# A change to a kernel

A Trainium2 kernel in raw Bass. Each change is traced through the code before it is run; then its result is given, and at the end why.

## The inputs

From the reference program:

~~~python
D_MODEL = 1024
BATCH = 1
SEQ = 512
DEPTH = 1
HEAD_DIM = 64
ATT_GROUPS = ((128, 1), (512, 4), (2048, 16))
HEADS_PER_GROUP = 4
N_ATT_HEADS = HEADS_PER_GROUP * len(ATT_GROUPS)
ATT_WIDTH = N_ATT_HEADS * HEAD_DIM
ATT_MERGED = HEADS_PER_GROUP * HEAD_DIM
BLK = 128
POOL_WINDOWS = (2, 4, 8, 16)
POOL_GROUP_WIDTH = 3 * D_MODEL // 16
POOL_WIDTH = POOL_GROUP_WIDTH * len(POOL_WINDOWS)
D_FF = 4 * D_MODEL
N_IN = 3 * ATT_WIDTH + POOL_WIDTH + 2 * D_MODEL
NORM_EPS = 1e-6
ALIBI_MAX_BIAS = 8.0
RET_W = 3 * D_MODEL // 8
RET_HEADS = RET_W // HEAD_DIM
HGRN_W = 3 * D_MODEL // 8
HGRN_HEADS = HGRN_W // HEAD_DIM
HGRN_DK = HEAD_DIM
GLA_W = D_MODEL // 4
GLA_HEADS = GLA_W // HEAD_DIM
GLA_DK = HEAD_DIM // 2
GLA_QK = GLA_HEADS * GLA_DK
GLA_GATE_RANK = 16
GLA_TAU = 16.0
D_MIX = RET_W + HGRN_W + GLA_W
CHUNK = 64
ROPE_BASE = 10000.0
EPS = 1e-6
F_MIN = 1e-30
N_GROUPS = 4
EXPERTS_PER_GROUP = 8
N_EXPERTS = N_GROUPS * EXPERTS_PER_GROUP
TOP_K_INNER = 2
N_MOD = 6
def setup_inputs(seed=0):
    out = dict(first_inputs(seed))
    for name, value in second_inputs(seed + 1).items():
        if name != "x":
            out[name + "_2"] = value
    return out
def setup_inputs(seed=0):
    import zlib
    import numpy as np
    out = dict(_drawn_inputs(seed))
    spreads = {}
    factors = {'norm_mix_g': 3.695,
     'norm_mlp_g': 2.948,
     'norm_mix_2': 6.343,
     'norm_ffn_2': 4.684,
     'ret_norm_2': 8.0,
     'hgrn_norm_2': 8.0,
     'gla_ba_2': 7.512,
     'gla_norm_2': 8.0,
     'router_group_b_2': 35.589,
     'router_expert_b_2': 22.605,
     'norm_final_2': 8.824}
    for name, (base, spread) in spreads.items():
        noise = np.random.default_rng([zlib.crc32(name.encode()), seed]).standard_normal(out[name].shape)
        drawn = base * np.exp(spread * noise) if base else spread * noise
        out[name] = jnp.asarray(drawn.astype(out[name].dtype))
    for name, factor in factors.items():
        out[name] = (out[name] * factor).astype(out[name].dtype)
    return out
~~~

## The kernel

This version passes the check below. Parts that the changes do not touch are left out, as marked.

~~~python
import numpy as np
import concourse.bass as bass
from concourse import mybir
from contextlib import ExitStack
F32 = mybir.dt.float32
F32R = mybir.dt.float32r
I32 = mybir.dt.int32
U32 = mybir.dt.uint32
ACT = mybir.ActivationFunctionType
ALU = mybir.AluOpType
AX = mybir.AxisListType
P = 128
S = 512
D = 1024
NC = S // P
# ... lines 16 to 19 left out
A0 = 0
# ... lines 21 to 33 left out
N_EXP = 32
N_GROUP, PER_GROUP = 4, 8
N_LOG = N_GROUP + N_EXP
BLOCK = 64
# ... lines 38 to 42 left out
OVER_AT = 16
# ... lines 44 to 49 left out
NEG = -1.0e30
# ... lines 51 to 57 left out
HALF = D // 2
KP = 6
def build(nc, t):
    ctx = ExitStack()
    with ctx:
# ... lines 63 to 79 left out
        EXP = sb("experts", [P, RING - 2, E_UNIT])
        X = sb("x", [P, NC, D])
        IDN = sb("ident", [P, P])
        COLS = sb("cols", [P, 72])
        SS = sb("sumsq", [P, 8])
# ... lines 85 to 90 left out
        PS = ctx.enter_context(nc.psum_tensor("ps", [P, 8, 512], F32))
        def ar(off, n, rows=P):
            return AR[0:rows, off:off + n]
# ... lines 94 to 135 left out
        EXPF = EXP[:, :, :].rearrange("p x n -> p (x n)")
        SCORES = [EXPF[:, 16384:18944], EXPF[:, 18944:21504], ar(8192, 2560)]
        MASK = EXPF[:, 21504:22528].bitcast(U32).rearrange("p (l s) -> p l s", l=8)
        OB = ar(19968, 512)
        DT = EXPF[:, 22528:24576].rearrange("p (b h s) -> p b h s", b=2, h=2)
        RET = [EXPF[:, 13824:16384], ar(17408, 2560)]
        GT = EXPF[:, 10752:12288].rearrange("p (a s) -> p a s", a=3)
        TOT = EXPF[:, 28672:30720].rearrange("p (a s) -> p a s", a=4)
        SQT = ar(20480, 512)
        RD = SS[:, 0:8]
# ... lines 146 to 148 left out
        IDXG, IDXS = ar(13080, 52).bitcast(U32), ar(13132, 52).bitcast(U32)
# ... lines 150 to 153 left out
        ROW_F = ar(13312, 1024)
# ... lines 155 to 159 left out
        H2 = EXPF[:, 16384:20480].rearrange("p (c n) -> p c n", c=NC)
        XTR = EXPF[:, 20480:22528].rearrange("p (b k n) -> p b k n", b=2, k=KD)
        JHOT, BHOT = ar(18432, 512).rearrange("p (x j) -> p x j", x=8), ar(18944, 512).rearrange("p (x a e) -> p x a e", x=8, a=2)
        ECMP = ar(18432, 20 * N_EXP, 1).rearrange("p (b e) -> p b e", b=20)
        NBC = ar(19072, 224).rearrange("p (e n) -> p e n", e=N_EXP)
# ... lines 165 to 176 left out
        OHS, POS = ar(20240, 160).rearrange("p (c e) -> p c e", e=N_EXP), ar(20400, 160).rearrange("p (c e) -> p c e", e=N_EXP)
# ... lines 178 to 184 left out
        SLOTS = [ar(0, E_UNIT), ar(E_UNIT, E_UNIT)] + [EXP[:, x, :] for x in range(RING - 2)]
        XG = ar(14336, 1536).rearrange("p (b n) -> p b n", b=3)
        XT = ar(15872, 1024).rearrange("p (b n) -> p b n", b=2)
        YB = ar(16896, 1024).rearrange("p (b n) -> p b n", b=2)
        SGM, HR = ar(17920, 128), ar(18048, 128)
# ... lines 190 to 195 stand in the diff
        hi_ready, lo_ready, unit_done = sem("hi_ready"), sem("lo_ready"), sem("unit_done")
        const_in = sem("const_in")
        stored = sem("stored")
        dve_link, pool_link = sem("dve_link"), sem("pool_link")
# ... lines 200 to 213 left out
        norm_sq, norm_rs, norm_xn, norm_tr, norm_ft, norm_hi, norm_lo = [
            sem("norm_" + x) for x in ("sq", "rstd", "scaled", "transposed", "gained", "hi", "lo")]
        def squares(act, j, added, count):
            def square(c):
# ... lines 218 to 221 left out
                act.activation(XN[:, c, :], X[:, c, :], ACT.Square, scale=D ** -0.5, accum_out=SS[:, c:c + 1]).then_inc(norm_sq, 1)
            def root(c):
                act.wait_ge(norm_sq, NC * j + c + 1)
                act.activation(SS[:, 4 + c:5 + c], SS[:, c:c + 1], ACT.Sqrt, bias=COLS[:, 58:59]).then_inc(norm_rs, 1)
# ... lines 226 to 238 left out
        def norm_act(act, j, gain=None, tiles=range(KD)):
            for k in tiles:
                act.wait_ge(norm_tr, KD * j + k + 1)
                src = PS[:, norm_bank(j, k), :]
                if gain is not None:
                    act.activation(UH[:, k, :], src, ACT.Copy, scale=COLS[:, gain + k:gain + k + 1]).then_inc(norm_hi, 1)
                else:
                    act.activation(UH[:, k, :], src, ACT.Identity, scale=MODC[:, 8 + k:9 + k], bias=MODC[:, k:k + 1]).then_inc(norm_hi, 1)
        RS_MIX = 3 * NC
        def norm_pe_chunks(pe, j):
            for c in range(NC):
                pe.wait_ge(norm_xn, NC * j + c + 1)
                for k in range(KD):
# ... lines 252 to 254 left out
                    for x in range(c + 1) if late else (c,):
                        last = pe.transpose(PS[:, norm_bank(j, k), x * P:(x + 1) * P], XN[:, x, k * P:(k + 1) * P], IDN[:, :])
                    if c == NC - 1:
                        last.then_inc(norm_tr, 1)
        def chunk_tr(pe, c):
            pe.wait_ge(norm_xn, NC * 2 + c + 1)
            for k in range(4):
                last = pe.transpose(PS[:, 4 + k, c * P:(c + 1) * P], XN[:, c, k * P:(k + 1) * P], IDN[:, :])
                if c == NC - 1:
                    last.then_inc(norm_tr, 1)
        def tile_tr(pe, k):
            for c in range(NC):
                last = pe.transpose(PS[:, k - 4, c * P:(c + 1) * P], XN[:, c, k * P:(k + 1) * P], IDN[:, :])
            last.then_inc(norm_tr, 1)
        def norm_scale(dve, link, j, chunks):
            for c in chunks:
                dve.wait_ge(norm_rs, NC * j + c + 1)
                link(dve.reciprocal(SS[:, 4 + c:5 + c], SS[:, 4 + c:5 + c]))
                dve.tensor_scalar(XN[:, c, :], X[:, c, :], SS[:, 4 + c:5 + c], None, ALU.mult).then_inc(norm_xn, 1)
        def norm_dve(dve, j, gain=None, tiles=range(KD)):
            for k in tiles:
                dve.wait_ge(norm_hi, KD * j + k + 1)
                src, hi = PS[:, norm_bank(j, k), :], UH[:, k, :].bitcast(F32)
                if gain is not None:
                    dve.scalar_tensor_tensor(UL[:, k, :], src, COLS[:, gain + k:gain + k + 1], hi, ALU.mult, ALU.subtract).then_inc(norm_lo, 1)
# ... lines 280 to 312 left out
        def tokens(pe, slot, src, ks, bank, chunk, start, stop):
# ... lines 314 to 356 left out
        moe_in, wr, logits = [sem(x) for x in ("moe_in", "router_weights", "logits")]
        xr_tr, xr_a, xr_d, h2_d = [sem(x) for x in ("router_x_transposed", "router_x_first", "router_x_last", "h2_scaled")]
        rt_arg, rt_exp = sem("route_arg"), sem("route_exp")
        route_mm, jb_d, route_d, idx_d = [sem("route_" + x) for x in ("mm", "onehots", "experts", "idx")]
        hd_out, xg_in = sem("h2_out"), [sem(f"x_in{x}") for x in range(3)]
        xt_tr, xt_cp, ht_tr, ht_cp = sem("x_transposed"), sem("x_copied"), sem("h_transposed"), sem("h_copied")
        m_sig, m_hid, y_cp = [sem("expert_" + x) for x in ("sig", "hid", "y")]
# ... lines 364 to 367 left out
        xg_zero = sem("x_zeroed")
        over_step, over_x, over_y, over_in = [sem("overflow_" + x) for x in ("steps", "x_in", "y_out", "weights_in")]
        gu_late = [d_in[1], const_in, pos_in, gm_in, mask_in, mrow_out, late_in]
        y_out, chunk_in = [sem("y_out0"), sem("y_out1")], [sem(f"chunk_in{c}") for c in range(NC)]
        fin_x, fin_d = sem("final_x"), sem("final_done")
# ... lines 373 to 424 left out
        def _(sp):
            sp.dma_start(X[:, 0, :], t["x"][:, 0, :]).then_inc(chunk_in[0], 16)
            sp.dma_start(COLS[:, :], t["cols"]).then_inc(const_in, 16)
            sp.dma_start(X[:, 2, :], t["x"][:, 2, :]).then_inc(chunk_in[2], 16)
            sp.dma_start(IDN[:, :], t["ident"]).then_inc(const_in, 16)
# ... lines 430 to 432 left out
            sp.dma_start(BIAS, t["bias"]).then_inc(late_in, 16)
# ... lines 434 to 451 left out
            for n in range(H0, K0):
# ... lines 453 to 457 left out
                elif n == H0 + 3:
# ... lines 459 to 470 left out
            def expert_part(b, part, signal):
                w = slice(UNIT * part, UNIT * part + UNIT)
# ... lines 473 to 477 left out
            sp.dma_start(GMB, t["mod_row"][0, 0:D].partition_broadcast(P)).then_inc(gm_in, 16)
# ... lines 479 to 489 left out
            def expert_weights(b):
                slot, e = place(b) % RING, t["w_exp"][b, :, :]
                before = place(b) - RING
                if before == OVER_AT:
                    sp.wait_ge(over_step, STEPS * n + 10)
                    before = None
                elif before > OVER_AT:
# ... lines 497 to 499 left out
                for part, signal in enumerate((gu_in, gu_late)):
                    w = slice(UNIT * part, UNIT * part + UNIT)
# ... lines 502 to 505 left out
            sp.dma_start(WR, t["w_router"]).then_inc(moe_in, 16)
            sp.dma_start(ROUTE, t["route_consts"]).then_inc(moe_in, 16)
            sp.dma_start(B_LOG, t["b_router"].partition_broadcast(P)).then_inc(moe_in, 16)
            sp.dma_start(IOTA, t["iota"]).then_inc(moe_in, 16)
            for h in range(2):
                sp.dma_start(GH[64 * h:64 * h + 64, :], t["mod_row"][0, D + HALF * h:D + HALF * h + HALF].partition_broadcast(64)).then_inc(moe_in, 16)
            sp.dma_start(ROW_F, t["norm_final_2"].partition_broadcast(P)).then_inc(moe_in, 16)
# ... lines 513 to 535 left out
            for b in range(RING, OVER_AT):
                expert_weights(b)
            sp.wait_ge(route_d, 1)
            n = sp.value_load(NRI, min_val=1, max_val=OVER)
            with sp.Fori(0, n) as j:
                e = sp.value_load(EBI[0:1, bass.ds(j, 1)], min_val=0, max_val=N_EXP - 1)
                sp.wait_ge(over_step, STEPS * j + 10)
# ... lines 543 to 560 stand in the diff
            if n >= 2:
                act.wait_ge(att_o, n - 1)
            act.activation(PTB[:, n % 2, 0:nb, :], PS[:, 2:4, :].rearrange("p b (c n) -> p (b c) n", c=4)[:, 0:nb, :],
                           ACT.Copy).then_inc(att_p, 1)
        def pair_out(act, n):
# ... lines 566 to 575 left out
        def _(act):
            for c in (1, 3):
                act.dma_start(X[:, c, :], t["x"][:, c, :]).then_inc(chunk_in[c], 16)
            act.wait_ge(xg_zero, 1)
            act.activation(SS[:, 7:8], SS[:, 6:7], ACT.Sqrt)
            squares(act, 0, None, 0)
# ... lines 582 to 592 stand in the diff
                split_hi(act, 0, n // 2, n % 2)
                act.wait_ge(unit_done, n + 1)
                j, b = n - B0, 2 * (n % 2)
                if j % 3 == 0:
                    act.activation(QK[:, 2 * j:2 * j + 2, :], PS[:, b:b + 2, :], ACT.Copy).then_inc(z_out, 1)
# ... lines 598 to 609 left out
            for a in range(KP):
                act.wait_ge(mix_mm, 1) if a < 3 else act.wait_ge(unit_done, E0)
                act.activation(VH[:, a, :], PS[:, a, :], ACT.Copy, scale=COLS[:, 8 + a:9 + a]).then_inc(mix_out, 1)
# ... lines 613 to 619 left out
            for n, (g, q, cs) in enumerate(steps):
                act.wait_ge(att_m, n + 1)
                for c in cs:
                    for hh in range(2):
                        col = st_col(g, q, hh)
                        e = scored(n, hh, c, 0 if c else 1, 2)
                        act.activation(e, e, ACT.Exp, bias=ST[:, c, col:col + 1], accum_out=ST[:, c, col + 4:col + 5]).then_inc(att_e, 1)
# ... lines 627 to 663 left out
            act.activation(CA[:, :], COLS[:, 24:32], ACT.Sigmoid).then_inc(c_act, 1)
# ... lines 665 to 684 left out
            def between_square(c):
                act.wait_ge(mo_add, 29 + c)
                act.activation(XN[:, c, :], X[:, c, :], ACT.Square, scale=D ** -0.5, accum_out=SS[:, c:c + 1]).then_inc(br_sq, 1)
                act.wait_ge(br_sq, c + 1)
                act.activation(SS[:, 4 + c:5 + c], SS[:, c:c + 1], ACT.Sqrt, bias=COLS[:, 58:59]).then_inc(br_rs, 1)
            def mix_square(c):
                act.wait_ge(x2_d, c + 1)
                act.activation(XN[:, c, :], X[:, c, :], ACT.Square, scale=D ** -0.5, accum_out=SS[:, c:c + 1]).then_inc(norm_sq, 1)
                act.wait_ge(norm_sq, NC * 2 + c + 1)
                act.activation(SS[:, 4 + c:5 + c], SS[:, c:c + 1], ACT.Sqrt, bias=COLS[:, 58:59]).then_inc(norm_rs, 1)
# ... lines 695 to 710 left out
            for n in range(H0, I0):
                if n > H0:
                    split_hi(act, 0, n // 2, n % 2)
                if n == H0 + 1:
# ... lines 715 to 717 left out
                    act.activation(SINS, TRG[:, 2, :], ACT.Sin, scale=COLS[:, 53:54]).then_inc(trig, 1)
                    act.activation(COS, TRG[:, 3, :], ACT.Sin).then_inc(trig, 1)
                if n % 2:
                    h = (n - H0) // 2
                    act.wait_ge(unit_done, n + 1)
                    for c in (0, 2):
                        act.activation(V2[:, c:c + 2, HALF * h:HALF * h + HALF], PS[:, 4 * (1 - h) + c:4 * (1 - h) + c + 2, :], ACT.Copy).then_inc(z2_out, 1)
# ... lines 725 to 736 left out
            for n in range(J0 + 3, J0 + 6):
# ... lines 738 to 746 left out
                act.activation(HK[:, j, :], PS[:, 2 * (n % 2) + 1, :], ACT.Sigmoid, scale=-1.0).then_inc(hsig, 1)
# ... lines 748 to 750 left out
            act.activation(GQ, PS[:, 0, :], ACT.Copy, scale=float(np.float32(32.0 ** -0.5))).then_inc(z2_out, 1)
# ... lines 752 to 759 left out
            act.activation(GT[:, 0, :], PS[:, 7, :], ACT.Identity, bias=COLS[:, 51:52]).then_inc(ga_f, 1)
# ... lines 761 to 763 left out
            act.activation(GT[:, 1, :], GT[:, 1, :], ACT.Exp, scale=-1.0).then_inc(ga_f, 1)
            act.wait_ge(ga_f, 3)
            act.activation(GT[:, 1, :], GT[:, 1, :], ACT.Ln, bias=1.0).then_inc(ga_f, 1)
            act.wait_ge(ga_f, 5)
            act.activation(GF, GT[:, 2, :], ACT.Exp, scale=1.0 / 16.0).then_inc(ga_f, 1)
            def evict(i):
# ... lines 770 to 773 left out
                act.activation(SQT, PS[:, 6, :], ACT.Square).then_inc(hn_sq, 1)
            def root(i):
                act.wait_ge(hn_mm, 2 * i + 1)
                act.activation(RD, PS[:, 7, 0:S:64], ACT.Sqrt, bias=COLS[:, 58:59]).then_inc(hn_rt, 1)
# ... lines 778 to 811 left out
            def x_first(c):
                act.wait_ge(xr_tr, c + 1)
# ... lines 814 to 816 left out
            def square(c):
                act.wait_ge(wo2_add, 5 + c)
                act.activation(H2[:, c, :], X[:, c, :], ACT.Square, scale=D ** -0.5, accum_out=SS[:, c:c + 1]).then_inc(norm_sq, 1)
            def h2_row(c):
                act.wait_ge(norm_rs, RS_MIX + 2 * c + 2)
                act.activation(H2[:, c, :], X[:, c, :], ACT.Copy, scale=SS[:, 4 + c:5 + c]).then_inc(h2_d, 1)
# ... lines 823 to 844 left out
            for b in range(OVER_AT):
                gate(b, b % 2)
            act.wait_ge(route_d, 1)
            n = act.value_load(NRI, min_val=1, max_val=OVER)
            with act.Fori(0, n) as j:
                act.wait_ge(over_step, STEPS * j + (STEPS + 4))
                act.activation(SGM, PS[:, 1, 0:P], ACT.Sigmoid).then_inc(over_step, 1)
# ... lines 852 to 859 stand in the diff
            dve.wait_ge(const_in, 16 * NCONST)
            norm_scale(dve, link, 0, range(NC))
            dve.wait_ge(hi_ready, 1)
            dve.tensor_tensor(WL[:, 0, :], RAW[:, 0, :], WH[:, 0, :].bitcast(F32), ALU.subtract).then_inc(lo_ready, 1)
            norm_dve(dve, 0, 0)
            for n in range(A0, B0):
# ... lines 866 to 869 left out
            for n in range(C0, D0):
                split_lo(dve, 0, n // 2, n % 2)
                if n == C0:
                    dve.wait_ge(pooled, 1)
                    for a, r0, r1, g in pieces:
# ... lines 875 to 880 stand in the diff
                dve.wait_ge(mix_out, a + 1)
                dve.scalar_tensor_tensor(VL[:, a, :], PS[:, a, :], COLS[:, 8 + a:9 + a], VH[:, a, :].bitcast(F32),
                                         ALU.mult, ALU.subtract).then_inc(mixed_lo, 1)
            dve.wait_ge(late_in, 16 * NLATE)
            link.inc(dve.memset(SBUFS[:, 0, 0:4:2, 0:P], NEG))
            link(dve.memset(ST, 0.0))
            for n, (g, q, cs) in enumerate(steps):
# ... lines 888 to 890 left out
                if g == 0:
# ... lines 892 to 897 left out
                    else:
                        for hh in range(2):
                            last = dve.scalar_tensor_tensor(sums[:, hh, :, :], PS[:, hh, :].rearrange("p (c k) -> p c k", c=2), 0.125,
                                                            tab[:, hh, :].unsqueeze(1).broadcast_to([P, 2, 256]), ALU.mult, ALU.add)
                            link.inc(last)
                        link.wait()
                else:
# ... lines 905 to 907 left out
                    for hh in range(2):
                        last = dve.scalar_tensor_tensor(sums[:, hh, :, :], PS[:, hh, :].rearrange("p (c k) -> p c k", c=4), 0.125,
                                                        tab[:, hh, :].unsqueeze(1).broadcast_to([P, NC, P]), ALU.mult, ALU.add)
# ... lines 911 to 913 left out
                dve.tensor_reduce(ST[:, cs[0]:cs[-1] + 1, col:col + 2].rearrange("p c h -> p h c"), sums, AX.X, ALU.max,
# ... lines 915 to 928 left out
            link(dve.tensor_reduce(TOP, minus_max.rearrange("p c g h -> p c h g"), AX.X, ALU.min))
            dve.tensor_tensor(WT, TOP.unsqueeze(2).broadcast_to(every), minus_max, ALU.subtract).then_inc(stat, 1)
            dve.wait_ge(stat, 6)
            link(dve.tensor_tensor(SUMW, WT, sums, ALU.mult))
            link(dve.tensor_reduce(NORM, SUMW.rearrange("p c g h -> p c h g"), AX.X, ALU.add))
            link(dve.reciprocal(NORM, NORM))
            dve.tensor_tensor(WT, WT, NORM.unsqueeze(2).broadcast_to(every), ALU.mult).then_inc(stat, 1)
# ... lines 936 to 954 left out
            def att_gate(j):
# ... lines 956 to 960 left out
                both = slice(2 * j, 2 * j + 2)
# ... lines 962 to 1003 left out
            dve.tensor_tensor(CA[:, :], CA[:, :], COLS[:, 24:32], ALU.mult).then_inc(c_act, 1)
# ... lines 1005 to 1009 left out
            def between_scale(c):
                dve.wait_ge(br_rs, c + 1)
                link(dve.reciprocal(SS[:, 4 + c:5 + c], SS[:, 4 + c:5 + c]))
                dve.scalar_tensor_tensor(X[:, c, :], X[:, c, :], SS[:, 4 + c:5 + c], NFB, ALU.mult, ALU.mult).then_inc(x2_d, 1)
# ... lines 1014 to 1058 left out
            dve.scalar_tensor_tensor(MODC[:, 8:16], PS[:, 0, 8:16], 1.0, COLS[:, 43:51], ALU.add, ALU.mult).then_inc(modf_d, 1)
# ... lines 1060 to 1115 left out
            def head_root(i):
                dve.wait_ge(hn_rt, i + 1)
                dve.reciprocal(RD, RD).then_inc(hn_d, 1)
# ... lines 1119 to 1123 left out
            def retention(j):
# ... lines 1125 to 1129 left out
                dve.tensor_tensor(near, PS[:, 0:2, :].rearrange("p h (c s) -> p h c s", c=4), decay[:, :, 0:P].unsqueeze(2).broadcast_to([P, 2, 4, P]), ALU.mult).then_inc(ret_a, 1)
# ... lines 1131 to 1185 left out
            def gated_out(x):
# ... lines 1187 to 1193 left out
                dve.tensor_tensor(TMPK[:, x % 2, :], PS[:, x, :], GMB[:, HALF * h:HALF * h + HALF], ALU.mult).then_inc(wo2_t, 1)
# ... lines 1195 to 1198 left out
            def x_last(c):
                dve.wait_ge(xr_tr, c + 1)
# ... lines 1201 to 1203 left out
            def router_weights():
                A, B = MODF[:, 8:16], MODF[:, 0:8]
                dve.wait_ge(moe_in, 112)
# ... lines 1207 to 1209 left out
                dve.tensor_tensor(WRA, WR, A.unsqueeze(2).broadcast_to([P, KD, N_LOG]), ALU.mult).then_inc(wr, 1)
                link(dve.tensor_tensor(WRB, WR, B.unsqueeze(2).broadcast_to([P, KD, N_LOG]), ALU.mult))
                dve.tensor_reduce(BWR, WRB.rearrange("p k n -> p n k"), AX.X, ALU.add).then_inc(wr, 1)
            def choose(c0):
                cs = slice(c0, c0 + 2)
                for c in range(c0, c0 + 2):
                    dve.wait_ge(norm_rs, RS_MIX + 2 * c + 2)
# ... lines 1217 to 1226 left out
                dve.tensor_tensor(RS[:, 0:4, cs].rearrange("p g c -> p c g"), GPAD[:, cs, 0:4], GTOP[:, cs, 0:1].broadcast_to([P, 2, 4]), ALU.subtract).then_inc(rt_arg, 1)
# ... lines 1228 to 1244 left out
                dve.tensor_tensor(OHS[:, cs, :], chosen[:, cs, 0, :], chosen[:, cs, 1, :], ALU.add).then_inc(jb_d, 1)
# ... lines 1246 to 1268 left out
            link.inc(dve.tensor_tensor(BHOT, OH.unsqueeze(2).broadcast_to([P, 8, 2, N_EXP]), TOKC.unsqueeze(3).broadcast_to([P, 8, 2, N_EXP]), ALU.mult))
            dve.wait_ge(route_mm, 1)
            pos = PS[:, 1, 0:160].rearrange("p (c e) -> p c e", e=N_EXP)
            link(dve.tensor_tensor(SLX.rearrange("p (c k) e -> p c k e", k=2), OH.rearrange("p (c k) e -> p c k e", k=2),
                                   pos[:, 0:NC, :].unsqueeze(2).broadcast_to([P, NC, 2, N_EXP]), ALU.mult))
            link(dve.tensor_reduce(SLOT, SLX, AX.X, ALU.add))
            dve.tensor_tensor(JHOT, IOTA.unsqueeze(1).broadcast_to([P, 8, BLOCK]), SLOT.unsqueeze(2).broadcast_to([P, 8, BLOCK]), ALU.is_equal).then_inc(jb_d, 1)
            dve.wait_ge(rt_exp, 1)
            link(dve.tensor_reduce(RS[:, 13, :], RS[:, 4:8, :].rearrange("p g c -> p c g"), AX.X, ALU.add))
# ... lines 1278 to 1280 left out
            link(dve.reciprocal(WGT[:, :, 0], RS[:, 13, :]))
            link(dve.tensor_tensor(WGT[:, :, 1], WGT[:, :, 0], RS[:, 9, :], ALU.mult))
            weight = WGT.rearrange("p c k -> p (c k)").unsqueeze(2)
            dve.tensor_tensor(SLX, OH, weight.broadcast_to([P, 8, N_EXP]), ALU.mult).then_inc(jb_d, 1)
            dve.wait_ge(route_mm, 2)
            dve.tensor_scalar(IDXG[:, 0:N_EXP], PS[:, 0, 0:N_EXP], COLS[:, 54:55], None, ALU.add).then_inc(idx_d, 1)
            dve.tensor_scalar(IDXS[:, 0:N_EXP], PS[:, 0, N_EXP:2 * N_EXP], COLS[:, 54:55], None, ALU.add).then_inc(idx_d, 1)
            link.inc(dve.tensor_copy(POS, pos))
            dve.wait_ge(route_mm, 3)
            link(dve.tensor_copy(WS[:, 0:N_EXP], PS[:, 7, 0:N_EXP]))
            def over_counts():
                link(dve.tensor_tensor(NBC, POS[:, NC, :].unsqueeze(2).broadcast_to([P, N_EXP, 7]), T64[:, 1:8].unsqueeze(1).broadcast_to([P, N_EXP, 7]), ALU.is_gt))
                link.inc(dve.memset(ENDA[:, 0:32], 0.0))
                link.inc(dve.memset(ENDB[:, 0:32], 0.0))
                link(dve.tensor_reduce(NB, NBC, AX.X, ALU.add))
# ... lines 1296 to 1300 left out
            def over_experts():
                end = ENDB[:, 32:64]
                link(dve.tensor_tensor(ECMP, end[0:1, :].unsqueeze(1).broadcast_to([1, 20, N_EXP]), IOTA[0:1, 0:20].unsqueeze(2).broadcast_to([1, 20, N_EXP]), ALU.is_le))
                link(dve.tensor_reduce(EB, ECMP, AX.X, ALU.add))
                link(dve.tensor_scalar(EBI, EB, float(N_EXP - 1), None, ALU.min))
                dve.tensor_scalar(NRI, end[0:1, 31:32], 1.0, None, ALU.max).then_inc(route_d, 1)
                link(dve.tensor_tensor(ENDA[:, 32:64], end, NB, ALU.subtract))
            def over_slots():
                first_block = ENDA[:, 32:64]
                link(dve.tensor_tensor(SLX, OH, first_block.unsqueeze(1).broadcast_to([P, 8, N_EXP]), ALU.mult))
                link.inc(dve.tensor_reduce(STS, SLX, AX.X, ALU.add))
                link(dve.tensor_tensor(GE, SLOT.unsqueeze(2).broadcast_to([P, 8, 7]), T64[:, 1:8].unsqueeze(1).broadcast_to([P, 8, 7]), ALU.is_ge))
                link(dve.tensor_reduce(POSF, GE, AX.X, ALU.add))
                link.inc(dve.tensor_scalar(NONE, POSF, 0.5, -1000.0, ALU.is_lt, ALU.mult))
                link.inc(dve.scalar_tensor_tensor(BO, STS, -1.0, POSF, ALU.add, ALU.add))
                link.inc(dve.scalar_tensor_tensor(SJ, POSF, -float(BLOCK), SLOT, ALU.mult, ALU.add))
                link.wait()
                link(dve.tensor_tensor(BO, BO, NONE, ALU.add))
            def over_onehots():
                link.inc(dve.tensor_tensor(JHOT, IOTA.unsqueeze(1).broadcast_to([P, 8, BLOCK]), SJ.unsqueeze(2).broadcast_to([P, 8, BLOCK]), ALU.is_equal))
                link(dve.tensor_tensor(BONE, IOTA[:, 0:20].unsqueeze(1).broadcast_to([P, 8, 20]), BO.unsqueeze(2).broadcast_to([P, 8, 20]), ALU.is_equal))
                link.inc(dve.tensor_tensor(BHOTO[:, :, 0:2, :], BONE.unsqueeze(2).broadcast_to([P, 8, 2, 20]), TOKC.unsqueeze(3).broadcast_to([P, 8, 2, 20]), ALU.mult))
                dve.tensor_tensor(BHOTO[:, :, 2, :], BONE, weight.broadcast_to([P, 8, 20]), ALU.mult).then_inc(jb_d, 1)
            def over_indices():
                dve.wait_ge(route_mm, 4)
                dve.tensor_scalar(IDXG[:, 32:52], PS[:, 7, 64:84], COLS[:, 54:55], None, ALU.add).then_inc(idx_d, 1)
                dve.tensor_scalar(IDXS[:, 32:52], PS[:, 7, 84:104], COLS[:, 54:55], None, ALU.add).then_inc(idx_d, 1)
                link(dve.tensor_copy(WS[:, 32:52], PS[:, 7, 104:124]))
            spread = [MODF[:, 8 * i:8 * i + 8].rearrange("p (h c) -> p c h", h=2).unsqueeze(3).broadcast_to([P, 4, 2, BLOCK]) for i in range(2)]
# ... lines 1330 to 1342 left out
            def y_copy(b, y, weight):
                dve.scalar_tensor_tensor(YB[:, y, :], PS[:, 5 + y, :], weight, GH, ALU.mult, ALU.mult).then_inc(y_cp, 1)
            def y_static(b):
                dve.wait_ge(m_down, b + 1)
                if b >= 2:
                    dve.wait_ge(y_out[b % 2], 16 * (b // 2))
                y_copy(b, b % 2, WS[:, b:b + 1])
            def overflow():
# ... lines 1351 to 1353 left out
                with dve.Fori(0, n) as j:
# ... lines 1355 to 1358 left out
                    dve.tensor_copy(WSC, WS[:, bass.ds(j + N_EXP, 1)])
                    dve.wait_ge(over_step, STEPS * j + (STEPS + 5))
                    dve.tensor_tensor(SGM, SGM, PS[:, 1, 0:P], ALU.mult).then_inc(over_step, 1)
                    dve.wait_ge(over_step, STEPS * j + (STEPS + 6))
                    dve.tensor_tensor(HR, SGM, PS[:, 1, P:2 * P], ALU.mult).then_inc(over_step, 1)
                    dve.wait_ge(over_step, STEPS * j + (STEPS + 8))
                    dve.tensor_copy(HT[:, 0, :], PS[:, 4, 0:P]).then_inc(over_step, 1)
# ... lines 1366 to 1371 stand in the diff
                    overflow()
                hidden(b, b % 2)
                if b < N_EXP - 1:
                    x_copy(b + 1, (b + 1) % 2)
                if b:
                    y_static(b - 1)
# ... lines 1378 to 1380 left out
                elif b == 4:
                    over_experts()
                elif b == 5:
                    over_slots()
                elif b == 6:
# ... lines 1386 to 1406 stand in the diff
            def window(dst, cur, d):
                link.inc(pool.tensor_copy(dst[:, :, 0:d], cur[:, :, 0:d]))
                link.inc(pool.tensor_tensor(dst[:, :, d:S], cur[:, :, d:S], cur[:, :, 0:S - d], ALU.add))
            window(PEVEN, PZ, 1)
            link.wait()
# ... lines 1412 to 1473 left out
            for lev in range(1, 8):
                n, at, was = 512 >> lev, 512 - (1024 >> lev), 512 - (2048 >> lev)
                for a in (slice(3, 4), slice(0, 3)):
                    if lev > 1:
                        x = TOT[:, a, was:was + 2 * n]
                    else:
                        x = HF if a.start == 0 else GF.unsqueeze(1)
# ... lines 1481 to 1499 left out
            pool.memset(XG, 0.0).then_inc(xg_zero, 1)
            for c in range(NC):
                pool.wait_ge(wo2_t, c + 1)
                xs = X[:, c, 0:HALF]
                pool.tensor_tensor(xs, xs, TMPK[:, c % 2, :], ALU.add).then_inc(wo2_add, 1)
            def rstd(x):
                pool.wait_ge(norm_sq, NC * 3 + x + 1)
                c = x % NC
                pool.tensor_scalar(SS[:, c:c + 1], SS[:, c:c + 1], EPS, None, ALU.add).then_inc(norm_rs, 1)
                pool.wait_ge(norm_rs, RS_MIX + 2 * x + 1)
                pool.tensor_tensor(SS[:, 4 + c:5 + c], SS[:, c:c + 1], COLS[:, 60:61], ALU.pow).then_inc(norm_rs, 1)
            for c in range(NC):
                rstd(c)
# ... lines 1513 to 1515 left out
            halves_of_y = t["y"].rearrange("t (h n) -> (t h) n", h=2)
            def gather(b, buf, index, signal):
                pool.indirect_dma_start(XG[:, buf, :], None, halves_of_h2, bass.IndirectOffsetOnAxis(ap=index, axis=0),
                                        bounds_check=2 * S - 1, oob_is_err=False).then_inc(signal, 16)
# ... lines 1520 to 1530 stand in the diff
                gather(0, OVER_AT % 3, IDXG[:, 32:33], over_x)
                pool.wait_ge(xt_tr, OVER_AT)
                gather(OVER_AT + 1, place(OVER_AT + 1) % 3, IDXG[:, OVER_AT + 1:OVER_AT + 2], xg_in[place(OVER_AT + 1) % 3])
                for b in range(OVER_AT - 4, OVER_AT - 1):
# ... lines 1535 to 1538 left out
                with pool.Fori(0, n) as j:
                    pool.wait_ge(over_step, STEPS * j + (STEPS + 1))
                    pool.tensor_tensor(ENDA[:, 0:8], ENDB[:, 0:8], ENDB[:, 0:8], ALU.add)
                    pool.tensor_copy(IDXC[:, 0:1], IDXG[:, bass.ds(j + (N_EXP + 1), 1)])
                    pool.drain()
                    gather(0, OVER_AT % 3, IDXC[:, 0:1], over_x)
                    pool.wait_ge(over_step, STEPS * j + (STEPS + 11))
                    pool.tensor_tensor(ENDA[:, 8:16], ENDB[:, 0:8], ENDB[:, 0:8], ALU.add)
                    pool.tensor_copy(IDXC[:, 1:2], IDXS[:, bass.ds(j + N_EXP, 1)])
# ... lines 1548 to 1551 left out
            for b in range(N_EXP):
                if b != OVER_AT + 1:
                    if b >= 3:
                        pool.wait_ge(xt_tr, b - 1 if b == OVER_AT else b - 2)
                    gather(b, place(b) % 3, IDXG[:, b:b + 1], xg_in[place(b) % 3])
                if b == OVER_AT:
# ... lines 1558 to 1567 stand in the diff
            norm_pe_chunks(pe, 0)
            for n in range(A0, V0):
                unit_is_in(pe, n)
                if n >= 2:
                    pe.wait_ge(z_out, n - 1)
                for m in range(2):
                    last = feature(pe, n % 2, m, P, 256, U, 2 * (n % 2) + m, norm=0 if n == A0 and m == 0 else None)
# ... lines 1575 to 1577 left out
            for c in range(NC):
                for k in range(KD):
                    tok = slice(P * c, P * c + P)
# ... lines 1581 to 1590 left out
            for n in range(C0, D0):
                unit_is_in(pe, n)
                for c in range(NC):
                    for k in range(4):
                        kk = 4 * (n - C0) + k
                        last = three(pe, PS[:, 4 + c, :], (UH[:, kk, c:S:4], UL[:, kk, c:S:4]), wpair(n % 2, 512 * k, 512), kk == 0, kk == KD - 1)
# ... lines 1597 to 1615 left out
            def transposes(n):
# ... lines 1617 to 1619 left out
                for x, (hh, c, b) in enumerate(blks(n)):
                    last = pe.transpose(PS[:, 2 + x // 4, P * (x % 4):P * (x % 4) + P], scored(n, hh, c, b, b + 1), IDN[:, :])
# ... lines 1622 to 1634 left out
            def attention_scores(n):
# ... lines 1636 to 1638 left out
                for c in cs:
                    for hh in range(2):
                        r = slice(64 * hh, 64 * hh + 64)
# ... lines 1642 to 1662 left out
            for c in range(NC):
                last = pe.transpose(PS[0:48, 0, P * c:P * c + P], ST[:, c, :], IDN[:, :])
# ... lines 1665 to 1742 left out
            def mod_row(bank, src):
                pe.matmul(PS[0:1, bank, :], COLS[:, 59:60], ACC[:, src:src + HALF], start=True, stop=True).then_inc(mod_mm, 1)
# ... lines 1745 to 1985 left out
            def router_x(c):
# ... lines 1987 to 1992 left out
                last.then_inc(xr_tr, 1)
# ... lines 1994 to 2014 left out
            pe.wait_ge(jb_d, 2)
            pe.matmul(PS[:, 1, 0:160], TRI, OHS.rearrange("p c e -> p (c e)"), start=True, stop=False)
            for c in range(NC):
                last = pe.matmul(PS[:, 1, N_EXP * (c + 1):160].rearrange("p (c e) -> p c e", e=N_EXP), ONES,
                                 OHS[:, c, :].unsqueeze(1).broadcast_to([P, NC - c, N_EXP]), start=False, stop=c == NC - 1)
            last.then_inc(route_mm, 1)
            pe.wait_ge(jb_d, 3)
            for x in range(8):
                for g in range(2):
                    last = pe.matmul(PS[BLOCK * g:BLOCK * g + BLOCK, 0, 0:64], JHOT[:, x, :], BHOT[:, x, :, :], start=x == 0, stop=x == 7)
            last.then_inc(route_mm, 1)
            pe.wait_ge(jb_d, 4)
            for x in range(8):
                for g in range(2):
                    last = pe.matmul(PS[BLOCK * g:BLOCK * g + BLOCK, 7, 0:N_EXP], JHOT[:, x, :], SLX[:, x, :], start=x == 0, stop=x == 7)
            last.then_inc(route_mm, 1)
            def over_index():
                pe.wait_ge(jb_d, 5)
                for x in range(8):
                    for g in range(2):
                        last = pe.matmul(PS[BLOCK * g:BLOCK * g + BLOCK, 7, 64:124], JHOT[:, x, :], BHOTO[:, x, :, :], start=x == 0, stop=x == 7)
                last.then_inc(route_mm, 1)
            def x_tr(b, buf, x, landed, count):
                pe.wait_ge(landed, count)
                for c in range(4):
                    last = pe.transpose(PS[:, 2 + x, P * c:P * c + P], XG[:, buf, P * c:P * c + P], IDN[:, :])
                    if (b, c) == (OVER_AT - RING + 3, 0):
# ... lines 2042 to 2044 left out
            def gate_up(b, slot, x, bank, count):
                pe.wait_ge(xt_cp, 2 * b + 2)
                pe.wait_ge(gu_in[slot], gu_base[slot] + count)
                for k in range(KD):
# ... lines 2049 to 2051 left out
                    for g in range(2):
                        last = pe.matmul(PS[BLOCK * g:BLOCK * g + BLOCK, bank, 0:256], XT[:, x, P * c + BLOCK * h:P * c + BLOCK * h + BLOCK],
                                         SLOTS[slot][:, HALF * k + 256 * g:HALF * k + 256 * g + 256], start=k == 0, stop=k == KD - 1)
                last.then_inc(unit_done, 1)
            def h_tr(b, count):
                pe.wait_ge(m_hid, count)
                pe.transpose(PS[:, 4, 0:P], HR, IDN[:, :]).then_inc(ht_tr, 1)
            def down(b, slot, x, count):
                pe.wait_ge(ht_cp, b + 1)
                pe.wait_ge(dn_in[slot], count)
                if b >= 2:
                    pe.wait_ge(y_cp, b - 1)
                for k in range(2):
                    for g in range(2):
                        w = 2 * UNIT + D * k + HALF * g
                        last = pe.matmul(PS[BLOCK * g:BLOCK * g + BLOCK, 5 + x, :], HT[:, x, BLOCK * k:BLOCK * k + BLOCK],
                                         SLOTS[slot][:, w:w + HALF], start=k == 0, stop=k == 1)
# ... lines 2069 to 2075 left out
            def overflow():
                pe.wait_ge(route_d, 1)
                n = pe.value_load(NRI, min_val=1, max_val=OVER)
                pe.wait_ge(xt_cp, 2 * OVER_AT + 2)
                with pe.Fori(0, n) as j:
                    pe.wait_ge(over_x, 16 * j + 16)
                    for c in range(4):
                        last = pe.transpose(PS[:, 3, P * c:P * c + P], XG[:, OVER_AT % 3, P * c:P * c + P], IDN[:, :])
# ... lines 2084 to 2086 left out
                    for k in range(KD):
                        h, c = k // 4, k % 4
                        for g in range(2):
                            last = pe.matmul(PS[BLOCK * g:BLOCK * g + BLOCK, 1, 0:256], XT[:, 1, P * c + BLOCK * h:P * c + BLOCK * h + BLOCK],
                                             SLOTS[OVER_SLOT][:, HALF * k + 256 * g:HALF * k + 256 * g + 256], start=k == 0, stop=k == KD - 1)
                    last.then_inc(over_step, 1)
                    pe.wait_ge(over_step, STEPS * j + (STEPS + 7))
                    pe.transpose(PS[:, 4, 0:P], HR, IDN[:, :]).then_inc(over_step, 1)
                    pe.wait_ge(over_step, STEPS * j + (STEPS + 9))
                    for k in range(2):
                        for g in range(2):
                            w = 2 * UNIT + D * k + HALF * g
                            last = pe.matmul(PS[BLOCK * g:BLOCK * g + BLOCK, 5, :], HT[:, 0, BLOCK * k:BLOCK * k + BLOCK],
                                             SLOTS[OVER_SLOT][:, w:w + HALF], start=k == 0, stop=k == 1)
# ... lines 2101 to 2103 left out
            for b in range(N_EXP):
                if b == OVER_AT:
                    pe.wait_ge(y_cp, b - 1)
# ... lines 2107 to 2110 left out
                if b < N_EXP - 1:
                    x_static(b + 1)
                if b:
                    down_static(b - 1)
                h_tr(b, b + 1)
# ... lines 2116 to 2121 stand in the diff
ATT_HEADS = 12
RET_HEADS = 6
HEAD_DIM = 64
def _rows(w, n0, n, kp=P):
    return w[:, n0:n0 + n].reshape(w.shape[0] // kp, kp, n).transpose(1, 0, 2)
# ... lines 2127 to 2132 left out
def _square(w, units, h_cols=HALF):
    for h in range(2):
        for kh in range(2):
            units.append(_unit(_rows(w[HALF * kh:HALF * kh + HALF], HALF * h, HALF)))
def _weight_units(t):
# ... lines 2138 to 2144 left out
    for kh in range(2):
        u.append(_unit(_rows(w[HALF * kh:HALF * kh + HALF], 1792, HALF)))
# ... lines 2147 to 2158 left out
    u.append(_unit(_rows(t["w_att_out"][0], 0, D)))
    _square(t["w_out"][0], u)
    for g in range(4):
        for s in range(4):
            u.append(_unit(_rows(t["w_mlp_in"][0], D * g + 256 * s, 256)))
        _square(t["w_mlp_out"][0][D * g:D * g + D], u)
# ... lines 2165 to 2180 left out
def _expert_units(t):
    rows = []
    for e in range(N_EXP):
        gate, up = t["expert_w_gate_2"][0, e], t["expert_w_up_2"][0, e]
        gate_up = np.concatenate([gate[:, :P], up[:, :P], gate[:, P:], up[:, P:]], 1)
        rows.append(np.concatenate([_unit(_rows(gate_up[:HALF], 0, HALF)), _unit(_rows(gate_up[HALF:], 0, HALF)),
                                    _unit(_rows(t["expert_w_down_2"][0, e], 0, D))], 1))
    return np.stack(rows)
def _cols(t):
# ... lines 2190 to 2199 left out
    c[:, 52] = np.tile((f(10000.0) ** (-np.arange(0, 64, 2, dtype=f) / 64)).astype(f), 4)
    c[:, 54] = FAR + np.arange(P) // BLOCK
# ... lines 2202 to 2207 left out
def _constants():
    f = np.float32
    c = {"ident": np.eye(P, dtype=f)}
# ... lines 2211 to 2216 left out
    slopes = (2.0 ** (-8.0 * (np.arange(ATT_HEADS) + 1.0) / ATT_HEADS)).astype(f)
    bias = np.full((P, 2048), NEG, f)
    q = np.arange(P)[:, None]
    band = P + q - np.arange(2 * P)[None]
    own = q - np.arange(P)[None]
    for h in range(HEADS_GRP):
        bias[:, 256 * h:256 * h + 256] = np.where((band >= 0) & (band <= P), -(slopes[h] * band.astype(f)), f(NEG))
        far = (4 * own).astype(f)
        bias[:, 1024 + P * h:1024 + P * h + P] = np.where(own >= 0, -(slopes[4 + h] * far), f(NEG))
        bias[:, 1536 + P * h:1536 + P * h + P] = np.where((own >= 0) & (own % 4 == 0), -(slopes[8 + h] * far), f(NEG))
    c["bias"] = bias
# ... lines 2228 to 2234 left out
    decay = np.zeros((RET_HEADS, P, S), f)
    key, tok = np.arange(P)[:, None], np.arange(S)[None]
# ... lines 2237 to 2241 left out
    tok = np.arange(P)[None]
# ... lines 2243 to 2247 left out
    c["iota"] = np.tile(np.arange(BLOCK, dtype=f), (P, 1))
    route = np.zeros((P, 280), f)
    route[:, 0:P] = np.triu(np.ones((P, P)), 1)
    route[:, P:2 * P] = 1
    tok = np.arange(S).reshape(NC, P).T
    places = np.stack([np.stack([2 * tok, 2 * (tok + S * k)], -1) for k in range(2)], 2)
# ... lines 2254 to 2259 stand in the diff
    from concourse.bass_utils import run_bass_kernel_spmd
    t = {name: np.asarray(a) for name, a in inputs.items()}
    data = _constants()
    data["x"] = np.ascontiguousarray(t["x"][0].reshape(NC, P, D).transpose(1, 0, 2))
# ... lines 2264 to 2276 left out
    for name, a in data.items():
        arrays["in_" + name] = a
        aps[name] = nc.dram_tensor("in_" + name, list(a.shape), mybir.dt.from_np(a.dtype), kind="ExternalInput").ap()
    aps["mod_row"] = nc.dram_tensor("mod_row", [1, 2 * D], F32, kind="Internal").ap()
    aps["gates"] = nc.dram_tensor("gates", [2, P, 8, S], F32, kind="Internal").ap()
    aps["h2"] = nc.dram_tensor("h2", [S, D], F32, kind="Internal").ap()
    aps["y"] = nc.dram_tensor("y", [2 * S, D], F32, kind="Internal").ap()
    aps["out"] = nc.dram_tensor("out", [1, S, D], F32, kind="ExternalOutput").ap()
# ... lines 2285 to 2287 left out
~~~

## The check

Each version is built for the chip and then run in the instruction-level simulator with its race detector on. The run must end, and the outputs must be finite and agree with the reference within bounds. A version can fail by a data race, a semaphore race, a deadlock, NaN or inf, wrong values, a read of memory that it has not written, or a refusal by the build. The simulator fills memory that was never written with NaN and refuses most reads of bytes that still belong to an earlier tile.

## Change 1, to the kernel above

~~~diff
--- before.py
+++ after.py
@@ -190,6 +190,9 @@
         HT = ar(18176, 256).rearrange("p (b n) -> p b n", b=2)
         YC = ar(0, 8192).rearrange("p (c k n) -> p c k n", c=NC, k=2)
         YBO = ar(18432, 512)
+        SEL, SELF = [ar(20000, 512), ar(18944, 512)], ar(20512, 2)
+        ZERO = EXPF[:, 12288:13312]
+        SUM_BANK = (2, 0, 4, 6)
         YW = ar(8192, 4096).rearrange("p (c n) -> p c n", c=NC)
         TMPK = ar(18432, 1024).rearrange("p (b s) -> p b s", b=2)
         loaded = [sem("loaded0"), sem("loaded1")]
@@ -543,18 +546,20 @@
                 for part in range(3):
                     w = slice(UNIT * part, UNIT * part + UNIT)
                     sp.dma_start(SLOTS[OVER_SLOT][:, w], t["w_exp"][bass.ds(e, 1), :, w].rearrange("o p n -> p (o n)")).then_inc(over_in, 16)
+            sp.wait_ge(route_mm, 4)
+            sp.dma_start(SEL[1], t["tokens"]).then_inc(moe_in, 16)
             for b in range(OVER_AT, N_EXP):
                 expert_weights(b)
             sp.wait_ge(over_y, 16 * n + 16)
-            sp.wait_ge(y_out[0], 16 * (N_EXP // 2))
-            sp.wait_ge(y_out[1], 16 * (N_EXP // 2))
+            sp.wait_ge(y_out[0], 16 * (N_EXP // 2 - 1))
+            sp.wait_ge(y_out[1], 16 * (N_EXP // 2 - 1))
             for c in range(NC):
                 for k in range(2):
                     sp.dma_start(YC[:, c, k, :], t["y"][S * k + P * c:S * k + P * c + P, :]).then_inc(chunk_in[c], 16)
             for c in range(NC):
                 sp.wait_ge(fin_d, c + 1)
                 sp.dma_start(t["out"][0, P * c:P * c + P, :], X[:, c, :]).then_inc(stored, 16)
-            sp.wait_ge(stored, 16 * NC)
+            sp.wait_ge(stored, 32 * NC)
         def pt_copy(act, n):
             nb = len(blks(n))
             act.wait_ge(att_t, n + 1)
@@ -582,11 +587,17 @@
             act.wait_ge(loaded[0], 16)
             act.activation(WH[:, 0, :], RAW[:, 0, :], ACT.Copy).then_inc(hi_ready, 1)
             norm_act(act, 0, 0)
+            def clear_y(i):
+                if i == 0:
+                    act.wait_ge(xg_zero, 2)
+                act.dma_start(t["y"][2 * P * i:2 * P * i + 2 * P, :].rearrange("(p a) n -> p a n", a=2), ZERO.unsqueeze(1).broadcast_to([P, 2, D])).then_inc(stored, 16)
             for n in range(A0, V0):
                 split_hi(act, 0, n // 2, n % 2)
                 act.wait_ge(unit_done, n + 1)
                 act.activation(PZ[:, 2 * n:2 * n + 2, :], PS[:, 2 * (n % 2):2 * (n % 2) + 2, :], ACT.Copy).then_inc(z_out, 1)
+                clear_y(n - A0)
             split_hi(act, 0, V0 // 2, V0 % 2)
+            clear_y(3)
             act.wait_ge(unit_done, V0 + 1)
             act.activation(VT[:, :, 0:256], PS[:, 2:4, :].rearrange("p b (c n) -> p (b c) n", c=2), ACT.Copy).then_inc(z_out, 1)
             for n in range(B0, C0):
@@ -852,8 +863,10 @@
             for b in range(OVER_AT, N_EXP):
                 gate(b, b % 2)
             for c in range(NC):
-                act.wait_ge(fin_x, c + 1)
-                act.activation(YW[:, c, :], X[:, c, :], ACT.Square, scale=D ** -0.5, accum_out=SS[:, c:c + 1]).then_inc(norm_sq, 1)
+                act.wait_ge(xr_tr, NC + c + 1)
+                act.activation(YW[:, c, :].rearrange("p (h n) -> p h n", h=2), PS[:, SUM_BANK[c]:SUM_BANK[c] + 2, :], ACT.Square, scale=D ** -0.5, accum_out=SS[:, c:c + 1]).then_inc(norm_sq, 1)
+                act.wait_ge(norm_sq, NC * 4 + c + 1)
+                act.activation(SS[:, 4 + c:5 + c], SS[:, c:c + 1], ACT.Sqrt, bias=COLS[:, 58:59]).then_inc(norm_rs, 1)
         @block.vector
         def _(dve):
             link = Link(dve, dve_link)
@@ -875,6 +888,7 @@
                         dve.scalar_tensor_tensor(PZ[r0:r1, a, :], pool_sum(a, r0, r1, g), 1.0 / (2 << g), PZ[r0:r1, a, :],
                                                  ALU.mult, ALU.subtract).then_inc(pooled, 1)
                     dve.wait_ge(pool_hi, 1)
+                    dve.wait_ge(stored, 16 * NC)
                     dve.tensor_tensor(VL[:, 0:KP, :], PZ, VH[:, 0:KP, :].bitcast(F32), ALU.subtract).then_inc(pool_lo, 1)
             lo(dve, E0)
             for a in range(KP):
@@ -1366,6 +1380,11 @@
                     dve.wait_ge(over_step, STEPS * j + (STEPS + 10))
                     dve.wait_ge(over_y, 16 * j + 16)
                     dve.scalar_tensor_tensor(YBO, PS[:, 5, :], WSC, GH, ALU.mult, ALU.mult).then_inc(over_step, 1)
+            def selectors():
+                dve.wait_ge(moe_in, 160)
+                link(dve.tensor_copy(SELF, IDXG[:, N_EXP - 2:N_EXP]))
+                link(dve.tensor_scalar(SEL[0], SEL[1], SELF[:, 0:1], None, ALU.is_equal))
+                dve.tensor_scalar(SEL[1], SEL[1], SELF[:, 1:2], None, ALU.is_equal).then_inc(jb_d, 1)
             x_copy(0, 0)
             for b in range(N_EXP):
                 if b == OVER_AT:
@@ -1386,21 +1405,30 @@
                     over_onehots()
                 elif b == 9:
                     over_indices()
-            y_static(N_EXP - 1)
-            def finish(c):
-                dve.wait_ge(norm_rs, RS_MIX + 2 * NC + 2 * c + 2)
-                dve.scalar_tensor_tensor(X[:, c, :], X[:, c, :], SS[:, 4 + c:5 + c], ROW_F, ALU.mult, ALU.mult).then_inc(fin_d, 1)
-            for c in range(NC):
+                elif b == OVER_AT + 2:
+                    selectors()
+            def add_rows(c):
                 dve.wait_ge(chunk_in[c], 48)
                 link(dve.tensor_tensor(X[:, c, :], X[:, c, :], YC[:, c, 0, :], ALU.add))
                 dve.tensor_tensor(X[:, c, :], X[:, c, :], YC[:, c, 1, :], ALU.add).then_inc(fin_x, 1)
-                if c:
-                    finish(c - 1)
-            finish(NC - 1)
+            add_rows(0)
+            y_static(N_EXP - 1)
+            add_rows(1)
+            add_rows(2)
+            def finish(c):
+                dve.wait_ge(norm_rs, RS_MIX + 2 * NC + c + 1)
+                link(dve.reciprocal(SS[:, 4 + c:5 + c], SS[:, 4 + c:5 + c]))
+                dve.scalar_tensor_tensor(X[:, c, :].rearrange("p (h n) -> p h n", h=2), PS[:, SUM_BANK[c]:SUM_BANK[c] + 2, :], SS[:, 4 + c:5 + c],
+                                         ROW_F.rearrange("p (h n) -> p h n", h=2), ALU.mult, ALU.mult).then_inc(fin_d, 1)
+            finish(0)
+            add_rows(3)
+            for c in range(1, NC):
+                finish(c)
         @block.gpsimd
         def _(pool):
             link = Link(pool, pool_link)
             pool.memset(SS[:, :], 0.0).then_inc(xg_zero, 1)
+            pool.memset(ZERO, 0.0).then_inc(xg_zero, 1)
             pool.wait_ge(const_in, 16 * NCONST)
             pool.wait_ge(late_in, 16 * NLATE)
             pool.wait_ge(z_out, NU_A)
@@ -1520,11 +1548,12 @@
             def scatter_rows(rows, index, signal):
                 pool.indirect_dma_start(halves_of_y, bass.IndirectOffsetOnAxis(ap=index, axis=0), rows, None,
                                         bounds_check=4 * S - 1, oob_is_err=False).then_inc(signal, 16)
-            pool.wait_ge(xg_zero, 2)
+            pool.wait_ge(xg_zero, 3)
             def store(b):
                 pool.wait_ge(y_cp, b + 1)
                 if b == 0:
                     pool.wait_ge(idx_d, 2)
+                    pool.wait_ge(stored, 16 * NC)
                 scatter_rows(YB[:, b % 2, :], IDXS[:, b:b + 1], y_out[b % 2])
             def overflow():
                 pool.wait_ge(idx_d, 4)
@@ -1558,10 +1587,8 @@
                     overflow()
                 elif 4 <= b and not OVER_AT < b < OVER_AT + 3:
                     store(b - 4)
-            for b in range(N_EXP - 4, N_EXP):
+            for b in range(N_EXP - 4, N_EXP - 2):
                 store(b)
-            for c in range(NC):
-                rstd(NC + c)
         @block.tensor
         def _(pe):
             pe.wait_ge(const_in, 16 * NCONST)
@@ -2116,6 +2143,29 @@
                 if b == 8:
                     over_index()
             down_static(N_EXP - 1)
+            def place_rows(c, x):
+                for h in range(2):
+                    r = slice(BLOCK * h, BLOCK * h + BLOCK)
+                    pe.matmul(PS[:, SUM_BANK[c] + h, :], SEL[x][r, P * c:P * c + P], YB[r, x, :], start=x == 0, stop=False)
+            def sum_rows(c):
+                pe.wait_ge(fin_x, c + 1)
+                for h in range(2):
+                    last = pe.matmul(PS[:, SUM_BANK[c] + h, :], IDN[:, :], X[:, c, HALF * h:HALF * h + HALF], start=False, stop=True)
+                last.then_inc(xr_tr, 1)
+            pe.wait_ge(jb_d, 6)
+            pe.wait_ge(y_cp, N_EXP - 1)
+            for c in range(3):
+                place_rows(c, 0)
+            pe.wait_ge(y_cp, N_EXP)
+            place_rows(0, 1)
+            place_rows(1, 1)
+            sum_rows(0)
+            place_rows(2, 1)
+            sum_rows(1)
+            place_rows(3, 0)
+            place_rows(3, 1)
+            sum_rows(2)
+            sum_rows(3)
 POOL_TAPS = 16
 MIX_BLOCKS = ((0, 1), (0, 1, 2), (1, 2))
 HEADS_GRP = 4
@@ -2254,6 +2304,7 @@
     route[:, 256:272] = places.reshape(P, 16) - FAR
     route[:, 272:280] = BLOCK * np.arange(8)
     c["route_consts"] = route
+    c["tokens"] = 2 * np.tile(np.arange(S, dtype=f), (P, 1)) + (np.arange(P) // BLOCK).astype(f)[:, None]
     return c
 def kernel(**inputs):
     import concourse.bacc as bacc
~~~

### Trace

1. The hunks, in order.
 - Names: SEL at AR 20000:20512 and 18944:19456, SELF at 20512:20514, ZERO at EXPF 12288:13312, SUM_BANK (2, 0, 4, 6).
 - sp: waits route_mm 4 and loads `tokens` into SEL[1] (moe_in); y_out waits fall to 15 stores per parity; the final `stored` wait becomes 128.
 - act: four `clear_y` DMAs to DRAM y; the final squares read PSUM and act also does the square root.
 - dve: a `stored` wait before VL; `selectors` at b == 18; a new tail.
 - pool: memset of ZERO, xg_zero threshold 3, a `stored` wait before the first scatter, stores only to b = 29, tail rstd gone.
 - pe: `place_rows` and `sum_rows` at the end.
 - host: the `tokens` constant.

2. Clearing y. Pool does `memset(SS)` (xg_zero 1), then `memset(ZERO, 0.0)` (2). Act waits 1 before using SS and 2 before the first clear. Trips i = 0, 1, 2 come from the A0..V0 loop, whose PZ writes fill two of six tiles per trip, and `clear_y(3)` follows. Rows are 0:256, 256:512, 512:768, 768:1024, which is all of y. The source repeats by a zero step; the Trainium skill's DMA page allows a repeated source and forbids only a repeated destination. The later XG memset makes xg_zero 3, matching the pool wait.

3. `stored`. Clears give 64. Dve waits 64 before writing VL, and pool waits 64 before scatter 0. Output stores follow fin_d, far behind both waits, and bring 128 = 32*NC. Could an output store satisfy the 64? No: its data depends on scatter 0, which is behind that wait. Whether another writer touches EXPF 12288:13312 before stored 64 lies in omitted declarations; the added dve wait covers the VL write.

4. Selector contents. IDXG column b is the one-hot sum of 2*tok - FAR plus FAR + p//64, so 2*tok + p//64 for a filled slot and at least FAR otherwise. `tokens` holds 2*t + p//64, at most 1023, float32. An empty slot keeps FAR, already out of range for `bounds_check=2*S - 1`, so its selector row is zero. `tensor_copy` converts u32 to the float SELF. SEL[0] is formed before SEL[1] is overwritten in place, and link waits separate them.

5. Selector storage. SEL[1] covers BHOT and part of NBC. The sp load waits route_mm 4, which the last index matmuls raise after over_onehots; NBC was consumed in over_counts earlier. SEL[0] covers OHS and most of POS, SELF two more columns of POS. OHS is read before route_mm 1, POS by over_counts; dve writes at b = 18. Some other aliases are in omitted lines.

6. Counts for the selectors. Does jb_d reach 6? choose gives 2, JHOT 3, SLX 4, over_onehots 5, selectors 6: yes. For moe_in, printed loads are WR, ROUTE, B_LOG, IOTA, two GH and ROW_F: 112, matching the earlier wait. The new load adds 16, giving 128 on the printed lines, while selectors waits 160. Two further increments would have to be in omitted sp lines such as 513 to 535, gated later than the 112 wait. The printed part cannot settle this; it remains a hang risk.

7. Reuse of slots 0 and 1. EXPF extends to 30720, five units of 6144, so RING is taken as 7. With overflow at place 16, block 27 has place 28, slot 0; block 28 has place 29, slot 1; blocks 29, 30, 31 use slots 2, 3, 4. Sp waits for 15 stores per parity, so stores 28 and 29 have ended, and so have their down matmuls. YC at 0:8192 and YW at 8192:12288 therefore overwrite finished weights. `y_static(30)` and `y_static(31)` each need 240, exactly what stores 28 and 29 supply.

8. Tail progress. Dve's `add_rows(0)` needs stores 28 and 29, which need y_cp 30, made in trip b = 30. Then y_static(31) gives y_cp 32, add_rows 1 and 2 give fin_x 3, and finish(0) needs act's root of chunk 0. That needs xr_tr 5; pe reaches sum_rows(0) with y_cp 32 and fin_x 1. add_rows(3) then feeds sum_rows(3). No cycle.

9. Banks. At y_cp 31 bank 5 is drained. Banks 2 and 3 were released by x_copy(31), 0 and 1 by the hidden step before h_tr(31), and 4 by ht_cp before down(31). So c = 0, 1, 2 may start while dve reads bank 6 for block 31. Banks 6 and 7 are touched only after y_cp 32. Each h uses its own row tile and its own bank, so the skill's PSUM warning about different row tiles on one bank does not bite. `start` is true on x == 0 for each bank, and identity closes the group.

10. Values. YB[64h:64h+64, x] holds half h of block 30 + x, already weighted, and K = 64 operands share partitions. DRAM y is zero where blocks 30 and 31 were not stored, so each contribution appears once. Empty slots multiply finite data by zero. fp32 operands keep precision.

11. Norm counts. norm_sq stands at 16, so 4*NC + c + 1 is right. norm_rs stands at 12 + 8 = 20, so RS_MIX + 2*NC + c + 1 is right. Act's Sqrt with bias COLS 58, as in other norms of this kernel, plus dve's reciprocal replaces the pow. finish has one PSUM tensor input, and its X write follows pe's X read through act.

12. Weighing. The riskiest new access is the bank and YB reuse at the end, closed by `pe.wait_ge(y_cp, N_EXP - 1)` and `pe.wait_ge(y_cp, N_EXP)`. The only unresolved count is moe_in 160, which rests on unseen increments; the other counts agree exactly. The forecast is a pass, with a deadlock there as the main alternative.

Verdict before the run: it passes the check (chance of passing: 69 in 100).

### Result

The version deadlocked.

~~~text
DeadlockException: Deadlock detected!
simulate(): machine quiescent with 27 timeline(s) still parked — deadlock:
  core 0 I-1456: parked on SemWait { wait: SyncWait { sync_type: semaphore, id: 104, ant_name: Some("unit_done"), wait_mode: sem_ge_imm, wait_value: Some(103), wait_reg: None }, receive_overhead_ns: 8 }
  core 0 I-3013: parked on SemWait { wait: SyncWait { sync_type: semaphore, id: 208, ant_name: Some("moe_in"), wait_mode: sem_ge_imm, wait_value: Some(160), wait_reg: None }, receive_overhead_ns: 7 }
[cut]
~~~

## Trying a fix

Step 6 found it: the message, cut after two waits, shows `moe_in` parked at 160, the wait in `selectors`; printed loads supply 128. The `tokens` load needs a reachable count independent of left-out lines. `stored` supplies one: 64 from clears, 80 with tokens, 144 after outputs.

~~~diff
--- before.py
+++ after.py
@@ -548,5 +548,5 @@
                     sp.dma_start(SLOTS[OVER_SLOT][:, w], t["w_exp"][bass.ds(e, 1), :, w].rearrange("o p n -> p (o n)")).then_inc(over_in, 16)
             sp.wait_ge(route_mm, 4)
-            sp.dma_start(SEL[1], t["tokens"]).then_inc(moe_in, 16)
+            sp.dma_start(SEL[1], t["tokens"]).then_inc(stored, 16)
             for b in range(OVER_AT, N_EXP):
                 expert_weights(b)
@@ -560,5 +560,5 @@
                 sp.wait_ge(fin_d, c + 1)
                 sp.dma_start(t["out"][0, P * c:P * c + P, :], X[:, c, :]).then_inc(stored, 16)
-            sp.wait_ge(stored, 32 * NC)
+            sp.wait_ge(stored, 32 * NC + 16)
         def pt_copy(act, n):
             nb = len(blks(n))
@@ -1382,5 +1382,5 @@
                     dve.scalar_tensor_tensor(YBO, PS[:, 5, :], WSC, GH, ALU.mult, ALU.mult).then_inc(over_step, 1)
             def selectors():
-                dve.wait_ge(moe_in, 160)
+                dve.wait_ge(stored, 16 * NC + 16)
                 link(dve.tensor_copy(SELF, IDXG[:, N_EXP - 2:N_EXP]))
                 link(dve.tensor_scalar(SEL[0], SEL[1], SELF[:, 0:1], None, ALU.is_equal))
~~~

The tokens load is issued before the weights of block 16, so `selectors` at b == 18 can reach 80. Its increment follows `route_mm` 4 and hence the 64 already awaited before VL, so the earlier waits stay exact; the output stores come after `selectors`. The new risk is an unseen user of `stored`, unlikely given the old final count of 64. A storage alias in left-out lines, hidden by the hang, weighs more. Chance of passing: 85 in 100.

The patched version passed the check.

The pass bears out the short count and shows `stored` reaching 80 and 144 in this kernel; the patched version was not run on a chip. The patch cures the fault and gives up nothing: dve has already waited for the 64 of the clears. "needs a reachable count independent of left-out lines" is too strong: keeping `moe_in` and waiting for 128, its printed total, would be another mend if no left-out line adds to it. No run tested the hunks separately.

## Why change 1 failed

A greater-or-equal wait passes only if increments reach its value; this is arithmetic from the code. Before the change, the seven printed loads matched `dve.wait_ge(moe_in, 112)`. A chip would hang too, because nothing there would supply what is missing, 32 by the printed loads; the Trainium skill's page on debugging hangs lists unsatisfiable semaphore waits as a cause. Not run.

The trace in hindsight. Step 6 had the right line and the right sums, then set them aside: "Two further increments would have to be in omitted sp lines". It left the gap open as a hang risk, and the forecast then counted on those increments without support. The same step's answer on `jb_d`, "selectors 6: yes", was false for this version: that increment stands behind the wait for 160 and is never made. For 160 to be right, the earlier kernel would have needed a total of 144, with 32 that no printed load or wait accounts for. The plain reading was a deadlock.

Step 8 closed with "No cycle", though pe's part of its chain stands behind `pe.wait_ge(jb_d, 6)`, whose sixth increment comes from `selectors`, and the dve loop stops at trip 18, long before the tail. That step looked for a cycle, while a wait with too few increments needs none.

Step 12's "the other counts agree exactly" gave good counts weight over the one that disagreed, and the forecast of a pass followed from that.

Step 5's "part of NBC" was a slip without effect on the result: NBC lies at 19072:19296, wholly inside SEL[1] at 18944:19456.

To carry over. When a change adds a load to an existing semaphore and a new wait on it, add its increments to those of all the other loads that can come before the wait, and compare the sum with the new wait. A wait above everything that can arrive is a deadlock. Where lines are left out, increments that nothing printed supports should not be supposed in order to fill the gap.
